# A change to a kernel

A Trainium2 kernel in Tile. Each change is traced through the code before it is run; then its result is given, and at the end why.

## The inputs

From the reference program:

~~~python
D_MODEL = 1024
BATCH = 1
SEQ = 512
DEPTH = 1
POOL_WINDOWS = (2, 4, 8, 16)
POOL_GROUPS = len(POOL_WINDOWS)
POOL_GROUP_W = 128
POOL_W = POOL_GROUPS * POOL_GROUP_W
N_HEADS = 8
HEAD_DIM = 64
N_KV_GROUPS = 2
HEADS_PER_GROUP = N_HEADS // N_KV_GROUPS
ATTN_W = N_HEADS * HEAD_DIM
KV_W = N_KV_GROUPS * HEAD_DIM
N_KV_SLOTS = 6
N_NSA_BRANCHES = 3
CMP_BLOCK = 32
CMP_STRIDE = 16
CMP_HIDDEN = 128
SEL_BLOCK = 64
N_SELECT = 16
WINDOW = 512
QUERY_CHUNK = 16
ROPE_THETA = 500000.0
ROT_DIM = HEAD_DIM // 4
N_MERGE = 2
D_FF = 2816
CONV_WIDTH = 3
IN_W = POOL_W + ATTN_W + N_KV_SLOTS * KV_W + N_HEADS * N_NSA_BRANCHES + N_MERGE * D_MODEL
RMS_EPS = 1e-6
NEG_INF = -1e30
SEL_FORCE = 1e9
kernel_name = "hybrid_pool_nsa_convffn"
_drawn_inputs = setup_inputs
def setup_inputs(seed: int = 0) -> dict:
    key = jax.random.key(seed)
    ks = jax.random.split(key, 20)
    f32 = jnp.float32
    def nrm(k, shape, s):
        return jax.random.normal(k, shape, f32) * s
    x = jax.random.normal(ks[0], (BATCH, SEQ, D_MODEL), f32)
    offsets = jax.random.randint(ks[1], (BATCH, 1), 0, 4096, dtype=jnp.int32)
    positions = (jnp.arange(SEQ, dtype=jnp.int32)[None, :] + offsets).astype(jnp.int32)
    return {
        "x": x,
        "positions": positions,
        "mix_norm_g": 1.0 + nrm(ks[2], (DEPTH, D_MODEL), 0.05),
        "w_in": nrm(ks[3], (DEPTH, D_MODEL, IN_W), D_MODEL ** -0.5),
        "q_norm_g": 1.0 + nrm(ks[4], (DEPTH, HEAD_DIM), 0.05),
        "k_norm_g": 1.0 + nrm(ks[5], (DEPTH, 3, HEAD_DIM), 0.05),
        "cmp_pe": nrm(ks[6], (DEPTH, 2, CMP_BLOCK, HEAD_DIM), 0.1),
        "cmp_w1": nrm(ks[7], (DEPTH, 2, CMP_BLOCK, HEAD_DIM, CMP_HIDDEN), (CMP_BLOCK * HEAD_DIM) ** -0.5),
        "cmp_w2": nrm(ks[8], (DEPTH, 2, CMP_HIDDEN, HEAD_DIM), CMP_HIDDEN ** -0.5),
        "pool_w": nrm(ks[9], (DEPTH, POOL_GROUPS, POOL_GROUP_W, POOL_GROUP_W), POOL_GROUP_W ** -0.5),
        "pool_scale": 1.0 + nrm(ks[10], (DEPTH, POOL_W), 0.1),
        "w_pool_out": nrm(ks[11], (DEPTH, POOL_W, D_MODEL), POOL_W ** -0.5),
        "w_nsa_out": nrm(ks[12], (DEPTH, ATTN_W, D_MODEL), ATTN_W ** -0.5),
        "w_out": nrm(ks[13], (DEPTH, D_MODEL, D_MODEL), D_MODEL ** -0.5),
        "ffn_norm_g": 1.0 + nrm(ks[14], (DEPTH, D_MODEL), 0.05),
        "w_up": nrm(ks[15], (DEPTH, D_MODEL, 2 * D_FF), D_MODEL ** -0.5),
        "conv_w": nrm(ks[16], (DEPTH, CONV_WIDTH, D_FF), CONV_WIDTH ** -0.5),
        "conv_b": nrm(ks[17], (DEPTH, D_FF), 0.01),
        "w_down": nrm(ks[18], (DEPTH, D_FF, D_MODEL), D_FF ** -0.5),
    }
def setup_inputs(seed=0):
    import zlib
    import numpy as np
    out = dict(_drawn_inputs(seed))
    spreads = {}
    factors = {'q_norm_g': 8.0, 'k_norm_g': 8.0, 'cmp_pe': 4.043, 'conv_b': 8.0}
    for name, (base, spread) in spreads.items():
        noise = np.random.default_rng([zlib.crc32(name.encode()), seed]).standard_normal(out[name].shape)
        drawn = base * np.exp(spread * noise) if base else spread * noise
        out[name] = jnp.asarray(drawn.astype(out[name].dtype))
    for name, factor in factors.items():
        out[name] = (out[name] * factor).astype(out[name].dtype)
    return out
~~~

## The kernel

This version passes the check below. Parts that the changes do not touch are left out, as marked.

~~~python
import math
from contextlib import ExitStack, contextmanager
import concourse.bass as bass
import concourse.tile as tile
from concourse import mybir
from concourse._compat import with_exitstack
F32 = mybir.dt.float32
F32R = mybir.dt.float32r
I32 = mybir.dt.int32
AF = mybir.ActivationFunctionType
ALU = mybir.AluOpType
AX = mybir.AxisListType.X
P = 128
T = 512
NT = 4
D = 1024
KD = 8
H = 8
DH = 64
NB = 31
FF = 2816
KF = 22
# ... lines 23 to 33 left out
for _n, _w in (("mixg", 8), ("ffng", 8), ("pscale", 4), ("convw", 66), ("convb", 22),
# ... lines 35 to 40 left out
for _n, _w in (("ident", 128), ("cmask", 128), ("valid", 4), ("recip", 64), ("inv", 8), ("mask", 512)):
    CST[_n] = (_o, _o + _w)
    _o += _w
NCST = CST["mask"][0]
# ... lines 45 to 50 stand in the diff
FILL = {f: (0, 0, 0, 0) for f in range(22)}
FILL.update({f: (0, 1, 0, 0) for f in range(3, 22)})
FILL[3] = (0, 4, 0, 0)
FILL.update({f: (0, 1, 1, 0) for f in range(8, 17)})
FILL.update({20: (0, 0, 0, 0), 21: (0, 0, 0, 0)})
# ... lines 56 to 61 left out
LANDS = (1.0, 1.0, 1.5, 1.5, 2.0, 2.0)
# ... lines 63 to 65 left out
def _span(x):
    ap = [list(v) for v in x.ap]
# ... lines 68 to 76 left out
def _cols(x):
    n = 1
    for _, c in list(x.ap)[1:]:
        n *= c
# ... lines 81 to 87 stand in the diff
        self.deps, self.succ, self.allocs, self.tiles = set(), [], [], set()
        self.due, self.port = 0.0, False
class Engine:
    def __init__(self, plan, name):
        self.plan, self.name = plan, name
    def __getattr__(self, method):
        def call(*a, **kw):
            self.plan.note(self.name, method, a, kw)
        return call
class Plan:
    OUT = ("out", "accum_out", "ap")
    FIFO = ("wraw", "whi", "wlo")
    def __init__(self, nc, found):
        self.found, self.made, self.slot = found, [], {}
        self.real = {"PE": nc.tensor, "ACT": nc.scalar, "DVE": nc.vector, "POOL": nc.gpsimd, "SP": nc.sync}
        self.engines = [Engine(self, n) for n in ("PE", "ACT", "DVE", "POOL", "SP")]
        self.ops, self.tag, self.writes, self.reads, self.users = [], {}, {}, {}, {}
        self.caps, self.rank, self.count, self.psum, self.early = {}, {}, {}, set(), {}
        self.fine = set()
        self.stream, self.open, self.after = "m", None, []
        self.span, self.lead, self.base = [0, 0], LEAD, BASE
    def tile(self, pool, shape, dt, name, tag, bufs, psum=False):
        if self.found:
            if tag not in self.caps:
                for i in range(bufs):
                    pool.tile(self.found[2][tag, i], dt, name=tag, tag="%s.%d" % (tag, i), bufs=1)
            at = self.found[1][len(self.made)]
            t = pool.tile(list(shape), dt, name=name, tag="%s.%d" % (tag, at), bufs=1)
        else:
            t = pool.tile(list(shape), dt, name=name, tag=tag, bufs=bufs)
        n = t.tensor.name
        self.made.append((n, list(shape)))
        self.tag[n] = tag
        self.caps[tag] = bufs
        self.users[n] = []
        self.rank[n] = self.count.get(tag, 0)
        self.count[tag] = self.rank[n] + 1
        if psum:
            self.psum.add(n)
        return t
# ... lines 128 to 133 left out
    def unit(self):
        self.open = "new"
        yield
        self.open = None
    @contextmanager
    def behind(self, *ops):
        old, self.after = self.after, list(ops)
        yield
        self.after = old
    def last(self):
        return self.ops[-1]
    def note(self, eng, method, a, kw):
# ... lines 146 to 158 left out
        ins = [v for v in a[1:] if hasattr(v, "tensor")]
        ins += [v for k, v in kw.items() if k not in self.OUT and hasattr(v, "tensor")]
        op.calls.append((method, a, kw))
        cost, tail, land = self.price(eng, method, outs, ins, a, kw)
        op.cost += cost
        op.port |= eng == "POOL" and method[:6] == "tensor" or eng == "DVE" and not any(
            x.tensor.name in self.psum for x in ins)
        op.tail = tail
        op.land = max(op.land, land)
        if kw.get("accum_op") is not None:
            ins.append(outs[0])
        for x, w in [(x, False) for x in ins] + [(x, True) for x in outs]:
            n = x.tensor.name
            if n not in self.tag:
                continue
            r = (0, 999, 0, 1 << 30) if n in self.psum and n not in self.fine else _span(x)
# ... lines 175 to 185 stand in the diff
    def price(self, eng, method, outs, ins, a, kw):
        n = max(_cols(x) for x in outs + ins)
        if method == "dma_start":
            x = outs[0]
            size = x.ap[0][1] * _cols(x) * 4 if hasattr(x, "ap") else 0
            return (0.87 if eng == "POOL" else 0.45), 0.0, size * (1.75 if kw.get("accum_op") is not None else 1.0)
        if eng == "PE":
# ... lines 193 to 214 stand in the diff
    def run(self, key, reserve, land, rate=RATE, extra=EXTRA, fixed=None):
        ops = self.ops
# ... lines 217 to 223 stand in the diff
        port, now, line = [0.0, ""], [0.0], [0]
        queue = {e: [] for e in engs}
        count = dict.fromkeys(engs, 0)
# ... lines 227 to 233 stand in the diff
                pool[o.eng].append(o)
        at = dict.fromkeys(heads, 0)
        done = {"m": 0.0, "f": 0.0}
        total = {s: sum(o.cost for o in l if s == "f" or self.span[0] <= o.i <= self.span[1]) for s, l in heads.items()}
        order = []
        def finish(o):
            for n in o.tiles:
                left[n] -= 1
                if not left[n]:
# ... lines 243 to 249 stand in the diff
            while True:
                act = [l for l in queue.values() if l and l[0][0] <= now[0]]
                t = min((l[0][0] for l in queue.values() if l and l[0][0] > now[0]), default=1e18)
                head = None
                if act:
                    l = min(act, key=lambda l: l[0][1])
# ... lines 256 to 262 left out
                if head:
                    o = head.pop(0)[2]
                    o.fin = t + land + (extra if o.eng == "POOL" else 0.0)
                    finish(o)
                    return True
# ... lines 268 to 273 stand in the diff
                if fixed:
                    past = [x[0] for x in f if x[1:] == slot[n]]
                    if not past:
                        return None
                    t = max(t, past[0])
                    continue
                if g in nxt and self.rank[n] != nxt[g] or n in self.early and self.early[n] != line[0]:
                    return None
                if len(f) < k + (0 if g != "pg" else ahead if n in self.early else reserve if o.stream == "f" else 0):
                    return None
                t = max(t, min(f)[0] if k == 1 else sorted(f)[k - 1][0])
            return max(t, clock[o.eng], port[0] if o.port and o.eng != port[1] else 0.0)
        def pick(e):
            if fixed:
# ... lines 288 to 308 left out
        while len(order) < len(ops):
# ... lines 310 to 316 left out
            if best is None:
                raise RuntimeError("no order found: %d of %d" % (len(order), len(ops)))
            w, o = best
            o.start = w
            clock[o.eng] = w + o.cost
            if o.port:
                port[:] = [w + o.cost, o.eng]
            o.fin = w + o.cost + o.tail
            if o.land:
                queue[o.eng].append([w + o.cost + 0.7, o.land / rate, o])
            count[o.eng] += 1
            if o.eng == "PE":
                at[o.stream] += 1
                if o.stream == "f" or self.span[0] <= o.i <= self.span[1]:
                    done[o.stream] += o.cost / total[o.stream]
# ... lines 332 to 337 stand in the diff
                slot[n] = past[1:]
                f.remove(past)
                for u in self.users.get(past[1], ()):
                    u.hand.append(o)
                if g in nxt:
# ... lines 343 to 348 stand in the diff
        settle(1e17)
        while settle(1e17):
            pass
        self.slot = slot
        return order, max(clock.values())
    def dues(self, order):
        lost, end, due = 0.0, 0.0, {}
        for o in order:
            if o.eng == "PE":
# ... lines 358 to 368 stand in the diff
                o.tiles.add(n)
        for o in self.ops:
            for d in o.deps:
                self.ops[d].succ.append(o)
        key = [float(o.i) for o in self.ops]
        best = None
        for i in range(tries):
            order, _ = self.run(key, reserve, LANDS[i % len(LANDS)])
            self.dues(order)
            key = [o.due for o in self.ops]
            fixed = {e: [o for o in order if o.eng == e] for e in ("PE", "ACT", "DVE", "POOL", "SP")}
            spans = sum(self.run(key, 0, *trial, fixed)[1] for trial in TRIALS)
            if best is None or spans < best[0]:
                best = (spans, [o.i for o in order], self.slot)
        size, at = {}, {n: x[1] for n, x in best[2].items()}
# ... lines 384 to 397 left out
def hybrid_layer(ctx: ExitStack, tc: tile.TileContext, found, first, xT, pos, par, cst, poolw, w1, wa, wb, wf,
                 wpo, wno, wout, wup, wdn, wdz, out):
    nc = tc.nc
    pl = Plan(nc, found)
    PE, ACT, DVE, POOL, SP = pl.engines
    sb = ctx.enter_context(tc.tile_pool(name="sb", bufs=1))
    ps = ctx.enter_context(tc.tile_pool(name="ps", bufs=1, space=bass.MemoryType.PSUM, reuse_waits="tile"))
    dr = ctx.enter_context(tc.tile_pool(name="dr", bufs=1, space=bass.MemoryType.DRAM))
# ... lines 406 to 408 left out
    def page(name, shape=(P, T), dt=F32):
        return pl.tile(sb, shape, dt, name, "pg", PAGES)
    def soon(name, dt=F32):
        t = page(name, dt=dt)
        pl.early[t.tensor.name] = len(pl.early)
        return t
    def keep(name, shape, dt=F32, bufs=1):
        return pl.tile(sb, shape, dt, name, "t_" + name, bufs)
    def bank(tag, shape=(P, T)):
        return pl.tile(ps, shape, F32, tag, tag, {"mm": 2, "tr": 3, "av": 1, "sc": 1}[tag], psum=True)
    def split(dst_hi, dst_lo, src, scale=None):
        if scale is None:
            ACT.activation(dst_hi, src, AF.Copy)
            DVE.tensor_sub(dst_lo, src, f32(dst_hi))
        else:
            ACT.activation(dst_hi, src, AF.Copy, scale=scale)
            DVE.scalar_tensor_tensor(dst_lo, src, scale, f32(dst_hi), op0=ALU.mult, op1=ALU.subtract)
    def split_by_dma(hi, lo, x):
        ACT.activation(lo, x, AF.Copy, scale=-1.0)
        POOL.dma_start(lo, x, accum_op=ALU.add)
        ACT.activation(hi, x, AF.Copy)
    def ring(name, dt=F32):
        return pl.tile(sb, (P, 1024), dt, name, name, RINGS[name])
    def weights(ap, width, lo="d"):
        raw, hi, low = ring("wraw"), ring("whi", F32R), ring("wlo", F32R)
        SP.dma_start(raw[:, :width], ap)
        if lo == "d":
            ACT.activation(low[:, :width], raw[:, :width], AF.Copy, scale=-1.0)
            POOL.dma_start(low[:, :width], raw[:, :width], accum_op=ALU.add)
            ACT.activation(hi[:, :width], raw[:, :width], AF.Copy)
        else:
            if lo == "w":
                DVE.tensor_copy(hi[:, :width], raw[:, :width])
            else:
                ACT.activation(hi[:, :width], raw[:, :width], AF.Copy)
            DVE.tensor_sub(low[:, :width], raw[:, :width], f32(hi[:, :width]))
# ... lines 445 to 450 stand in the diff
            c = slice((k - koff) * P, (k - koff + 1) * P)
            with pl.unit():
                PE.matmul(pt, wh[:, c], xh[k], start=(k == first), stop=False)
                PE.matmul(pt, wh[:, c], xl[k], start=False, stop=False)
                PE.matmul(pt, wl[:, c], xh[k], start=False, stop=(k == nk - 1))
    def rsqrt(dst, v, tmp):
        y, a = dst, tmp
        DVE.tensor_copy(a, v.bitcast(I32))
        DVE.tensor_scalar(y.bitcast(I32), a, -0.5, 1597463007.0, op0=ALU.mult, op1=ALU.add)
        for _ in range(3):
            DVE.scalar_tensor_tensor(a, y, -0.5, y, op0=ALU.mult, op1=ALU.mult)
            DVE.tensor_mul(a, a, v)
            DVE.scalar_tensor_tensor(y, a, 1.5, y, op0=ALU.add, op1=ALU.mult)
# ... lines 464 to 471 left out
    def R(n):
        return pr[:, PAR[n][0]:PAR[n][1]]
    ident = C("ident")
    cmask = keep("mask", (P, T))
    mask = cmask.rearrange("p (a b) -> p a b", a=NT)
# ... lines 477 to 482 left out
    mixg = x0[:, 0:8]
# ... lines 484 to 488 left out
    pt = bank("mm")
    for i in range(8):
        PE.matmul(pt[:, 0:P], ones, ones, start=(i == 0), stop=(i == 7))
    xr, xh, xl = [None] * KD, [None] * KD, [None] * KD
# ... lines 493 to 500 left out
    def round_a(k):
        wh, wl = wak[k]
# ... lines 503 to 516 left out
    rb = keep("rb", (P, T))
    def norm_rstd(acc_tile, dst, tag):
        pt = bank(tag)
# ... lines 520 to 529 left out
        pt = bank(tag)
# ... lines 531 to 539 left out
        xh[k], xl[k] = page("xh", dt=F32R), page("xl", dt=F32R)
# ... lines 541 to 607 left out
    vv, gates = [None] * NT, keep("gates", (P, NT, 24))
    bw = []
    for c, (k0, k1) in enumerate(((0, 3), (3, 6), (6, 8))):
# ... lines 611 to 617 left out
    for t in range(NT):
        pt = bank("mm")
        tk = slice(t * P, (t + 1) * P)
        for k in range(KD):
            wh, wl = bw[k]
# ... lines 623 to 633 left out
        vv[t] = v
    b_done = pl.last()
    vg = keep("vg", (P, 2, 2, NT, 2))
    DVE.tensor_scalar(gates, gates, 1.0, 0.5, op0=ALU.add, op1=ALU.mult)
# ... lines 638 to 661 left out
    pl.span = [pl.last().i, 0]
    QT, KT = {}, {}
# ... lines 664 to 667 left out
    def qk_transpose(t):
        pt, pk = bank("tr", (P, 4, P)), bank("tr", (P, 2, P))
# ... lines 670 to 678 left out
        for g in range(2):
# ... lines 680 to 682 left out
            k0, k1 = (KT[s, a, g][:, j] for s in range(2))
# ... lines 684 to 695 left out
    def feature(i, hi, lo):
        wh, wl = weights(flat(wf[i]), 1024)
        pt = bank("mm")
# ... lines 699 to 701 left out
    gpy, thn = [None] * 8, [None] * 8
    tdr = [pl.tile(dr, (P, T), F32, "tdr", "tdr", 8) for _ in range(8)]
    gdr = [pl.tile(dr, (P, T), F32, "gdr", "gdr", 8) for _ in range(8)]
# ... lines 705 to 707 left out
    with pl.on("f"):
# ... lines 709 to 738 left out
        def gate(lst, f, base):
            pt = feature(base + f, xh, xl)
            lst[f] = page("th")
            DVE.tensor_mul(lst[f], pt, rb)
            ACT.activation(lst[f], lst[f], AF.Tanh, scale=0.5)
            if lst is thn:
                SP.dma_start(tdr[f], thn[f])
        def mix(gi):
            hi, lo = pooled[gi]
            pt = bank("mm")
            with pl.unit():
                PE.matmul(pt, pwh[:, gi], hi, start=True, stop=False)
                PE.matmul(pt, pwh[:, gi], lo, start=False, stop=False)
                PE.matmul(pt, pwl[:, gi], hi, start=False, stop=True)
            yh_, yl_ = page("yph", dt=F32R), page("ypl", dt=F32R)
            split(yh_, yl_, pt, pscale[:, gi:gi + 1])
            yph.append(yh_)
            ypl.append(yl_)
        def pool_out(c):
            wh, wl = weights(wpo[c].rearrange("p a k n -> p (a k n)"), 1024)
            for f in (2 * c, 2 * c + 1):
                o = (f % 2) * 512
                pt = bank("mm")
# ... lines 762 to 773 stand in the diff
            SP.dma_start(pw, poolw)
        split(pwh, pwl, pw)
        pool_in(0)
        gate(thn, 7, 14)
        pool_in(1)
        mix(0)
        gate(gpy, 0, 6)
        pool_in(2)
        mix(1)
        gate(gpy, 1, 6)
        pool_in(3)
        mix(2)
        gate(gpy, 2, 6)
# ... lines 787 to 799 left out
    for i in range(2):
# ... lines 801 to 809 left out
        pt = bank("tr")
# ... lines 811 to 818 left out
        pt = bank("tr")
# ... lines 820 to 824 left out
        th = keep("hth", (P, 2, NB), bufs=2)
# ... lines 826 to 845 left out
    ks = keep("kcsp", (64, 2, 2, DH), F32R)
# ... lines 847 to 849 left out
    vst = keep("vst", (P, 2, 2, P), F32R)
# ... lines 851 to 862 left out
        pt = bank("tr")
# ... lines 864 to 869 left out
    PTc = {g: pl.tile(sb, (P, 2, T), F32R, "ptc", "ptc", 1) for g in range(2)}
# ... lines 871 to 874 left out
        pt = bank("tr", (P, NT, 2, 2, 32))
# ... lines 876 to 891 left out
        ACT.activation(e, e, AF.Exp, scale=-1.0)
# ... lines 893 to 910 left out
    def scores(h, i):
        g, hh = divmod(h, 4)
        n = i + 1
        pt = bank("sc", (P, 4, 2, P)) if n > 2 else bank("tr", (P, 2, 2, P))
# ... lines 915 to 929 left out
        for b in range(2):
            ACT.activation(pp[b], pp[b], AF.Exp, bias=sm[:, 0, b:b + 1], scale=-1.0,
                           accum_out=sm[:, 1, b:b + 1])
# ... lines 933 to 952 left out
        for (b, r), pt in zip(parts, pts):
            hi, lo = PZ[b] if r == 2 else (pl.tile(sb, (P, T), F32R, "pt", "pt", 6) for _ in range(2))
# ... lines 955 to 979 left out
    def av_out(h):
# ... lines 981 to 986 left out
        ACT.activation(tmp[0:64], o[64:128], AF.Copy)
        DVE.tensor_add(x[c * 64:(c + 1) * 64], o[0:64], tmp[0:64])
        if c == 1:
            split(Oh[h // 2], Ol[h // 2], x)
# ... lines 991 to 996 left out
    cmp_softmax(0)
    scores(0, 3)
    extra = {(0, 1): lambda: cmp_transpose(0)}
# ... lines 1000 to 1005 stand in the diff
                scores(h + 1, i)
        steps = (lambda: nxt(3), lambda: transposes(h, (0, 0), (0, 1), (0, 2)), lambda: nxt(2), lambda: None,
                 lambda: nxt(1), lambda: transposes(h, (1, 0), (1, 1), (1, 2)),
                 lambda: av(h, 0), lambda: nxt(0), lambda: av(h, 1), lambda: av_out(h))
        for si, step in enumerate(steps):
# ... lines 1011 to 1016 stand in the diff
    def any_bank():
        turn[0] += 1
        return bank(("mm", "tr", "tr", "mm", "tr", "av")[turn[0] % 6])
    H2 = T // 2
    LO, HI = slice(0, H2), slice(H2, T)
    def sums_of(b1, b2):
        ta, tb = page("ta"), page("tb")
        DVE.tensor_sub(ta[:, :H2], b1[:, :H2], b1[:, H2:])
        DVE.scalar_tensor_tensor(ta[:, H2:], ta[:, :H2], -1.0, b2[:, H2:], op0=ALU.mult, op1=ALU.subtract)
        DVE.tensor_sub(tb[:, :H2], b2[:, H2:], b1[:, H2:])
        DVE.scalar_tensor_tensor(tb[:, H2:], ta[:, H2:], -1.0, b2[:, :H2], op0=ALU.mult, op1=ALU.subtract)
        return ta, tb
# ... lines 1029 to 1038 stand in the diff
                    PE.matmul(back(bank_[:, :H2]), w[:, c], back(x(k)), start=k0 and k == 0 and j == 0,
                              stop=k == nk - 1 and j == 2, skip_group_check=True)
    def raws(w, row, first, second, when):
        r1, r2 = soon("r1")[:, :w], soon("r2")[:, :w]
        with pl.behind(*when):
# ... lines 1044 to 1070 stand in the diff
            lo, hi = soon("sl", F32R)[:, :w], soon("sh", F32R)[:, :w]
            split_by_dma(hi, lo, x)
            return hi, lo
        if pre:
            a11, a12 = pair(), pair()
            split(*a11, rl)
            split(*a12, rh)
        else:
            a1 = ring("whi", F32R)[:, :2 * w], ring("wlo", F32R)[:, :2 * w]
            split(*a1, rg)
            a11, a12 = (tuple(q[:, i * w:(i + 1) * w] for q in a1) for i in range(2))
        s3 = soon("s3")[:, :w]
        DVE.tensor_add(s3, rl, r1)
        h5 = summed(r2)
        DVE.tensor_add(r1, r1, r2)
        h3 = summed(s3)
        DVE.tensor_add(rl, rl, r1)
        h1 = summed(r1)
        h2 = pair()
        split(*h2, rl)
# ... lines 1091 to 1110 stand in the diff
            done(0, LO)
            product(by, h3, mv(3, 0), False, nk)
            add(o1, HI, by, -1)
            done(1, HI)
            product(bq, h4, mv(1, 1), False, nk)
            add(o0, HI, bq, 1)
            done(0, HI)
            def end():
                product(by, h5, mv(3, 1), False, nk)
                add(o1, LO, by, -1)
# ... lines 1121 to 1146 stand in the diff
    def take(f):
        gh[f], gl[f] = page("gh", dt=F32R), page("gl", dt=F32R)
        split(gh[f], gl[f], x2[f], ffng[:, f:f + 1])
        if f:
            sq = page("sq")
            ACT.activation(sq, x2[f], AF.Square)
# ... lines 1153 to 1173 stand in the diff
    nh, nl, th, tl = {}, {}, {}, {}
    yh, yl = [None] * KF, [None] * KF
    tt, t2 = ([x[:, 0], x[:, 1], y] for x, y in
              ((pl.tile(sb, (P, 2, T), F32R, "th", n, 1), pl.tile(sb, (P, T), F32R, "th", "t_" + m, 1))
               for n, m in (("ptc", "vst"), ("t_cst", "mask"))))
    tt.append(page("th", dt=F32R))
    t3 = [pl.tile(sb, (P, T), F32R, n, "t_" + n, 1) for n in ("oraw", "ot")]
    b11 = [[pl.tile(sb, (P, T), F32R, "nh", "pt", 6) for _ in range(2)] for _ in range(2)]
    def halves(k):
        u = [page("xb"), page("xb")]
        for x, j in zip(u, (k, k + 4)):
            DVE.scalar_tensor_tensor(x, x2[j], ffng[:, j:j + 1], rb, op0=ALU.mult, op1=ALU.mult)
        c = slice((k % 2) * H2, (k % 2 + 1) * H2)
# ... lines 1187 to 1197 left out
        ACT.activation(t, pg, AF.Identity, scale=convw[:, f, 2:3], bias=convb[:, f:f + 1])
# ... lines 1199 to 1204 left out
    def split_y(f, y):
# ... lines 1206 to 1213 left out
        if f > LAST:
            k = (f - LAST) // 2
            for i, x in enumerate(sums_of(ylast[f - 1], y)):
                zh[k, i], zl[k, i] = page("zh", dt=F32R), page("zl", dt=F32R)
                split(zh[k, i], zl[k, i], x)
    def movy(i, half):
        c = slice(half * H2, (half + 1) * H2)
        if i < 2:
            return tuple((lambda k, q=q: q[LAST + 2 * k + i][:, c]) for q in (yh, yl))
        return tuple((lambda k, q=q: q[k, i - 2][:, c]) for q in (zh, zl))
    def up_plain(f):
        pts = []
        for s in range(2):
            wh, wl = weights(flat(wup[f, s]), 1024, "v" if f in DIRECT else "d")
            pt = any_bank()
# ... lines 1229 to 1235 stand in the diff
            if f == 0 and s == 0:
                norm_rstd(acc, rstd2, "tr")
        pg, pv = pts
        y, g = page("y"), page("fg")
        DVE.tensor_mul(g, pg, rb)
        t = conv(f, g, g)
        DVE.tensor_mul(y, pv, rb)
        DVE.tensor_mul(y, y, t)
        split_y(f, y)
    def mov(i, half):
        if i == 0:
            return (lambda k: nh[k]), (lambda k: nl[k])
        if i == 1:
            return tuple((lambda k, q=q: q[k + 4][:, half * H2:(half + 1) * H2]) for q in (nh, nl))
        return tuple((lambda k, q=q: q[k, i - 2][:, half * H2:(half + 1) * H2]) for q in (th, tl))
    held, fills = [], []
# ... lines 1252 to 1255 left out
        for _ in range(n):
            if fills:
                fills.pop(0)(free)
    def dn_group(g):
# ... lines 1260 to 1264 left out
        def part(pt, c, a, k0, k1):
            wh, wl = box[c]
            s = slice(a * n * P, (a + 1) * n * P)
            mm3(pt, wh[:, s], wl[:, s], yh, yl, a0 + k0, a0 + k1, koff=a0, nk=a1, first=a0)
        def one(c, a, free):
            if a == 0:
                load(c)
            pt = any_bank() if free else bank("sc", (P, 2, T))[:, 0]
            part(pt, c, a, 0, n)
            DVE.tensor_add(x2[2 * c + a], pt, x2[2 * c + a])
        def both(free):
            load(0)
            pts = any_bank(), any_bank()
            for k0, k1 in ((0, n - 1), (n - 1, n)):
                for a in range(2):
                    part(pts[a], 0, a, k0, k1)
            for a in range(2):
                DVE.tensor_add(x2[a], pts[a], x2[a])
        if g == 0:
            fills.extend((both, lambda free: None))
        for c in range(g == 0, 4):
# ... lines 1286 to 1292 stand in the diff
        g, y = page("fg"), page("y")
        product(bx, a11, mov(0, 0), True)
        begun.append(pl.last())
        ACT.activation(by[:, :H2], bx[:, :H2], AF.Copy)
        more = list(held)
        del held[:]
        if more:
            more[0]()
        fill(n1, f == PLAIN)
        product(by, h2, mov(2, 1), False)
        ACT.activation(u2, by[:, :H2], AF.Copy)
        if more:
            more[1]()
# ... lines 1306 to 1313 left out
        def end1():
            product(by, h5, mov(3, 1), False)
            DVE.tensor_copy(y[:, :H2], by[:, :H2])
        def end2():
            product(bq, h4, mov(1, 1), False)
            DVE.tensor_add(g[:, H2:], bq[:, :H2], u2)
            t = conv(f, g, g)
            DVE.scalar_tensor_tensor(y, y, -1.0, t, op0=ALU.mult, op1=ALU.mult)
            split_y(f, y)
        held.extend((end1, end2))
    for f in range(KF):
# ... lines 1325 to 1327 left out
        if f < PLAIN:
# ... lines 1329 to 1337 left out
    def put(f, c):
        if f > 5:
            SP.dma_start(out[f, :, c], x2[f][:, c])
        elif c == (LO if f % 2 else HI):
# ... lines 1342 to 1348 stand in the diff
        return pl.search(TRIES, RESERVE)
    pl.emit()
_INS = ["first", "xT", "pos", "par", "cst", "poolw", "w1", "wa", "wb", "wf", "wpo", "wno", "wout", "wup", "wdn", "wdz"]
def _layout(x, positions, mix_norm_g, w_in, q_norm_g, k_norm_g, cmp_pe, cmp_w1, cmp_w2, pool_w,
# ... lines 1353 to 1357 left out
    A["xT"] = x.T.reshape(KD, P, T)
    A["first"] = np.concatenate([f(mix_norm_g)[0].reshape(KD, P).T, A["xT"][0]], axis=1)
    p = f(positions)[0]
    cpos = np.zeros(P, p.dtype)
    idx = np.minimum(16 * np.arange(32) + 31, T - 1)
# ... lines 1363 to 1381 left out
    mask = np.zeros((P, NT, P), np.float32)
# ... lines 1383 to 1405 left out
    A["wf"] = np.concatenate([tiles(kv[:, 0]), tiles(kv[:, 1]), tiles(w_in[:, :512]),
                              tiles(w_in[:, 1816:])])
    for n_, w in (("wpo", w_pool_out), ("wno", w_nsa_out)):
        A[n_] = tiles(f(w)[0]).reshape(4, 2, P, 4, P).transpose(0, 2, 1, 3, 4)
    A["wout"] = tiles(f(w_out)[0])
    A["wup"] = tiles(f(w_up)[0]).reshape(2, KF, P, KD, P).transpose(1, 0, 2, 3, 4)
# ... lines 1412 to 1416 left out
def kernel(**inputs):
# ... lines 1418 to 1424 left out
    for _ in range(2):
        nc = _bacc.Bacc("TRN2", target_bir_lowering=False, num_devices=1)
        args = [nc.dram_tensor(n, a.shape, _mybir.dt.from_np(a.dtype), kind="ExternalInput").ap()
                for n, a in arrays.items()]
        args.append(nc.dram_tensor("out", (KD, P, T), F32, kind="ExternalOutput").ap())
# ... lines 1430 to 1432 left out
    got = r.results[0]["out"].reshape(D, T).T
    return _np.ascontiguousarray(got)[None]
~~~

## The check

Each version is built for the chip and then run in the instruction-level simulator with its race detector on. The run must end, and the outputs must be finite and agree with the reference within bounds. A version can fail by a data race, a semaphore race, a deadlock, NaN or inf, wrong values, a read of memory that it has not written, or a refusal by the build. The simulator fills memory that was never written with NaN and refuses most reads of bytes that still belong to an earlier tile. Tile gives a tile its slot at its first write; tiles of one tag take their slots in the order in which the code first writes them, while other ready work may be reordered; a deadlock over slots is found when the kernel is built. The race detector takes semaphore waits and drains, with what follows from them, as order. Queue order serves between TensorE's matmuls and transposes, except in the row-tile case below; on another engine it does not order a compute instruction's write after an earlier compute instruction's read, whatever the distance. It also counts as data races, when nothing orders them, two engines on one PSUM bank and 32-partition quadrant, reads included; two matmuls from different row tiles of one tiling mode into one bank and quadrant; and two Pool instructions in which different Q7 cores both read or both write the same 16 partitions, the cores being counted from each operand's start partition. A wait on an engine's compute instruction covers its earlier compute instructions. Most reads of SBUF or PSUM bytes last written under another tensor's name are refused, padding included.

## Change 1, to the kernel above

~~~diff
--- before.py
+++ after.py
@@ -45,6 +45,8 @@
 PAGES = 56
 RINGS = {"wraw": 3, "whi": 3, "wlo": 3}
 PLAIN = 3
+LATE = ((0, 1), (4, 5))
+WPLAIN = 1
 DIRECT = (0, 1, 3)
 GROUPS = (0, 3, 7, 11, 14)
 AT = (3, 8, 12, 16)
@@ -81,7 +83,7 @@
     return n
 class Op:
     __slots__ = ("i", "eng", "calls", "cost", "tail", "land", "deps", "succ", "allocs", "tiles", "stream", "left",
-                 "ready", "start", "fin", "due", "hand", "port")
+                 "ready", "start", "fin", "due", "hand", "port", "lined")
     def __init__(self, i, eng, stream):
         self.i, self.eng, self.stream = i, eng, stream
         self.calls, self.cost, self.tail, self.land = [], 0.0, 0.0, 0
@@ -175,11 +177,10 @@
             past = list(self.writes.get(n, ()))
             if w:
                 past += self.reads.get(n, ())
-            for o, q in past:
-                if o is not op and r[0] < q[1] and q[0] < r[1] and r[2] < q[3] and q[2] < r[3]:
-                    op.deps.add(o.i)
+            met = [o for o, q in past if r[0] < q[1] and q[0] < r[1] and r[2] < q[3] and q[2] < r[3]]
+            op.deps.update(o.i for o in met if o is not op)
             (self.writes if w else self.reads).setdefault(n, []).append((op, r))
-            if not self.users[n]:
+            if not met and n not in op.allocs:
                 op.allocs.append(n)
             if op not in self.users[n][-1:]:
                 self.users[n].append(op)
@@ -193,22 +194,23 @@
             n = _cols(a[2])
             c = max(n / 2250.0 + (0.005 if n < 300 else 0.0), 0.109)
             return c * (2 if method == "matmul" and a[1].dtype == F32 else 1), 0.17, 0
+        few = sum(_cols(x) == 1 for x in ins)
         if eng == "ACT":
-            c = 0.19 + n * 0.000835
-            if any(_cols(x) == 1 for x in ins):
-                c += 0.09
-            if kw.get("accum_out") is not None:
-                c += 0.19
+            c = 0.19 + n * 0.00085 + 0.095 * few
             if a[2] in (AF.Sin,):
                 c += 1.28
-            return c, 0.0, 0
+            if kw.get("accum_out") is not None:
+                return 0.30 + n * 0.0008, 0.2, 0
+            over = 0.115 if any(x.tensor.name in self.psum for x in ins) else 0.1
+            return c - over, over, 0
         if eng == "DVE":
             wide = [x for x in ins if _cols(x) > 1]
-            if method == "tensor_tensor_reduce":
-                return 0.24 + n * 0.00105, 0.0, 0
+            c = 0.155 + 0.06 * few
             if len(wide) > 1 or method == "tensor_reduce" or any(x.tensor.name in self.psum for x in wide):
-                return 0.15 + n * (0.00105 if method != "scalar_tensor_tensor" else 0.00114), 0.0, 0
-            return 0.2 + n * 0.00054, 0.0, 0
+                c += n * 0.00105
+            else:
+                c += n * 0.00054
+            return c - 0.085, 0.085, 0
         if method == "memset":
             return 0.1 + n * 0.0008, 0.0, 0
         return 0.12 + n * 0.0023, 0.0, 0
@@ -217,7 +219,7 @@
         ahead = 0 if fixed else AHEAD
         engs = ("PE", "ACT", "DVE", "POOL", "SP")
         free = {t: [(0.0, "", i) for i in range(c)] for t, c in self.caps.items()}
-        slot = self.slot if fixed else {}
+        slot, got = self.slot if fixed else {}, set()
         nxt = {t: 0 for t in self.FIFO}
         left = {n: len(u) for n, u in self.users.items()}
         clock = dict.fromkeys(engs, 0.0)
@@ -227,7 +229,7 @@
         pool = {e: [] for e in engs}
         heads = {}
         for o in ops:
-            o.left, o.ready, o.start, o.hand = len(o.deps), 0.0, None, []
+            o.left, o.ready, o.start, o.hand, o.lined = len(o.deps), 0.0, None, [], False
             if o.eng == "PE":
                 heads.setdefault(o.stream, []).append(o)
             elif not o.left:
@@ -243,7 +245,7 @@
                     free[self.tag[n]].append((max(u.fin for u in self.users[n]) + 0.06, n, slot[n][1]))
             for s in o.succ:
                 s.left -= 1
-                s.ready = max(s.ready, o.start + o.cost if s.eng == o.eng and not o.land else o.fin + 0.06)
+                s.ready = max(s.ready, o.fin + 0.06 if s.eng != o.eng or o.land else o.start + o.cost if o.eng == "PE" else o.fin + 0.035)
                 if not s.left and s.eng != "PE":
                     pool[s.eng].append(s)
         def settle(limit):
@@ -268,6 +270,8 @@
         def when(o):
             t, seen = o.ready, {}
             for n in o.allocs:
+                if n in got:
+                    continue
                 g = self.tag[n]
                 seen[g] = k = seen.get(g, 0) + 1
                 f = free[g]
@@ -332,6 +336,9 @@
             else:
                 pool[o.eng].remove(o)
             for n in o.allocs:
+                if n in got:
+                    continue
+                got.add(n)
                 g = self.tag[n]
                 f = free[g]
                 past = [x for x in f if x[1:] == slot[n]][0] if fixed else min(f)
@@ -343,6 +350,7 @@
                     nxt[g] += 1
                 if n in self.early:
                     line[0] += 1
+                    o.lined = True
             order.append(o)
             if not o.land:
                 finish(o)
@@ -358,11 +366,16 @@
                 lost += max(0.0, o.start - end)
                 end = o.start + o.cost
                 due[o.i] = o.start - lost + self.base
+        line = 1e9
         for o in reversed(order):
             d = due.get(o.i, 1e9)
+            if o.lined:
+                d = min(d, line)
             for s in o.succ + o.hand:
                 d = min(d, s.due - 0.06 - (o.fin - o.start))
             o.due = d
+            if o.lined:
+                line = d
     def search(self, tries, reserve):
         for n, u in self.users.items():
             for o in u:
@@ -445,6 +458,13 @@
         return hi, low
     def flat(ap):
         return ap.rearrange("p k n -> p (k n)")
+    def mm3_by(order, pt, wh, wl, xh, xl):
+        for j, k in enumerate(order):
+            c = slice(k * P, (k + 1) * P)
+            with pl.unit():
+                PE.matmul(pt, wh[:, c], xh[k], start=(j == 0), stop=False)
+                PE.matmul(pt, wh[:, c], xl[k], start=False, stop=False)
+                PE.matmul(pt, wl[:, c], xh[k], start=False, stop=(j == len(order) - 1))
     def mm3(pt, wh, wl, xh, xl, k0, k1, koff=0, nk=None, first=0):
         nk = k1 if nk is None else nk
         for k in range(k0, k1):
@@ -762,12 +782,8 @@
                 mm3(pt, wh[:, o:o + 512], wl[:, o:o + 512], yph, ypl, 0, 4)
                 DVE.scalar_tensor_tensor(gpy[f], gpy[f], 1.0, pt, op0=ALU.add, op1=ALU.mult)
                 SP.dma_start(gdr[f], gpy[f])
-        gate(thn, 0, 14)
-        gate(thn, 1, 14)
         gate(thn, 2, 14)
         gate(thn, 3, 14)
-        gate(thn, 4, 14)
-        gate(thn, 5, 14)
         gate(thn, 6, 14)
         pw = page("pw", (P, 4, P))
         with pl.behind(turned[1]):
@@ -1000,6 +1016,7 @@
     extra[4, 0] = lambda: cmp_transpose(1)
     extra.update({(1, 2 + 4 * r): (lambda r=r: cmp_scores(1, r)) for r in range(2)})
     extra[2, 4] = lambda: cmp_softmax(1)
+    marks = []
     for h in range(H):
         def nxt(i):
             if h + 1 < H:
@@ -1011,6 +1028,7 @@
             step()
             if (h, si) in extra:
                 extra[h, si]()
+            marks.append(pl.last())
     tail = pl.last()
     pl.span[1] = tail.i
     turn = [0]
@@ -1029,10 +1047,10 @@
     def back(x):
         n = x.ap[1][1]
         return bass.AP(tensor=x.tensor, offset=x.offset + n - 1, ap=[list(x.ap[0]), [-1, n]])
-    def product(bank_, a, b, k0, nk=4):
+    def product(bank_, a, b, k0, nk=4, ks=None):
         ah, al = a
         bh, bl = b
-        for k in range(nk):
+        for k in ks or range(nk):
             c = slice(k * P, (k + 1) * P)
             with pl.unit():
                 for j, (w, x) in enumerate(((ah, bh), (ah, bl), (al, bh))):
@@ -1044,27 +1062,35 @@
             SP.dma_start(r1, first)
             SP.dma_start(r2, second)
         return w, row, r1, r2
-    def raws_of(i):
-        if i < KF:
-            return raws(512, flat(wup[i, 0]), flat(wup[i, 1, :, 0:4]), flat(wup[i, 1, :, 4:8]), begun[-1:])
-        i -= KF
-        if i < 4:
-            return raws(512, flat(wdz[2 * i]), flat(wdz[2 * i + 1, :, 0:4]), flat(wdz[2 * i + 1, :, 4:8]), begun[-1:])
+    SEQ = ([("g", i) for i in range(len(LATE))] + [("o", p) for p in range(WPLAIN, 4)] + [("u", f) for f in range(PLAIN, KF)] + [("d", p) for p in range(4)])
+    def raws_of(key, sooner=0):
+        kind, i = key
+        when = begun[-1 - sooner:][:1]
+        if kind == "o":
+            return raws(512, flat(wout[i]), flat(wout[i + 4, :, 0:4]), flat(wout[i + 4, :, 4:8]), when)
+        if kind == "g":
+            a, b = (wf[14 + f] for f in LATE[i])
+            return raws(512, flat(a), flat(b[:, 0:4]), flat(b[:, 4:8]), when)
+        if kind == "u":
+            return raws(512, flat(wup[i, 0]), flat(wup[i, 1, :, 0:4]), flat(wup[i, 1, :, 4:8]), when)
+        return raws(512, flat(wdz[2 * i]), flat(wdz[2 * i + 1, :, 0:4]), flat(wdz[2 * i + 1, :, 4:8]), when)
     ahead = []
-    def seven(i, pre=False):
+    def seven(key, pre=False):
         if not ahead:
-            ahead.append(raws_of(i))
+            ahead.append(raws_of(key))
         w, row, r1, r2 = ahead.pop()
         if pre:
             rl, rh = soon("ra"), soon("rb")
-            with pl.behind(tail):
+            with pl.behind(*begun[-1:]):
                 SP.dma_start(rl, row[:, :w])
                 SP.dma_start(rh, row[:, w:])
         else:
             rg = ring("wraw")[:, :2 * w]
             SP.dma_start(rg, row)
             rl, rh = rg[:, :w], rg[:, w:]
-        ahead.append(raws_of(i + 1))
+        n = SEQ.index(key) + 1
+        if n < len(SEQ):
+            ahead.append(raws_of(SEQ[n], {"g": 3, "o": 3}.get(key[0], 0)))
         def pair():
             return soon("sh", F32R)[:, :w], soon("sl", F32R)[:, :w]
         def summed(x):
@@ -1091,20 +1117,31 @@
         DVE.tensor_add(rh, rh, rl)
         h4 = summed(rh)
         return [a11, a12, h1, h2, h3, h4, h5]
-    def seven_into(o0, o1, w, mv, nk, done, last):
+    def seven_into(o0, o1, w, mv, nk, done, last, scale=None):
         a11, a12, h1, h2, h3, h4, h5 = w
         bx, by = any_bank(), any_bank()
         def add(o, half, b, c):
+            if scale:
+                DVE.scalar_tensor_tensor(o[:, half], b[:, :H2], c * scale, o[:, half], op0=ALU.mult, op1=ALU.add)
+                return
             (DVE.tensor_add if c > 0 else DVE.tensor_sub)(o[:, half], o[:, half], b[:, :H2])
         product(bx, a11, mv(0, 0), True, nk)
+        if scale:
+            begun.append(pl.last())
         ACT.activation(by[:, :H2], bx[:, :H2], AF.Copy)
         if last:
             last()
         def rest():
             bq = any_bank()
-            product(bq, h1, mv(2, 0), True, nk)
-            add(o1, HI, bq, -1)
-            product(by, h2, mv(2, 1), False, nk)
+            if last or scale:
+                product(bq, h1, mv(2, 0), True, nk)
+                add(o1, HI, bq, -1)
+                product(by, h2, mv(2, 1), False, nk)
+            else:
+                for ks in (range(nk - 1), (nk - 1,)):
+                    product(bq, h1, mv(2, 0), True, nk, ks)
+                    product(by, h2, mv(2, 1), False, nk, ks)
+                add(o1, HI, bq, -1)
             add(o0, HI, by, 1)
             product(bx, a12, mv(1, 0), False, nk)
             add(o0, LO, bx, 1)
@@ -1121,26 +1158,118 @@
                 done(1, LO)
             return end
         return rest()
-    mh, ml, nots = [None] * KD, [None] * KD, []
-    for c in (0, 2, 1, 3):
-        wh, wl = weights(wno[c].rearrange("p a k n -> p (a k n)"), 1024, "v")
+    def homes():
+        l = [pl.tile(sb, (P, T), F32R, "zs", "pt", 6) for _ in range(6)]
+        for n in ("ptc", "t_cst"):
+            x = pl.tile(sb, (P, 2, T), F32R, "zs", n, 1)
+            l += [x[:, 0], x[:, 1]]
+        l += [pl.tile(sb, (P, T), F32R, "zs", "t_" + n, 1) for n in ("vst", "mask", "oraw", "ot")]
+        return l + [page("zs", dt=F32R) for _ in range(2)]
+    mixg = R("mixg")
+    begun, pre = [marks[-20]], {}
+    spare = homes()
+    wx = {}
+    for k in range(4):
+        u = [page("xu"), page("xu")]
+        for x, j in zip(u, (k, k + 4)):
+            with pl.behind(marks[-20]):
+                SP.dma_start(x, xT[j])
+            if k < 4:
+                ACT.activation(x, x, AF.Copy, scale=mixg[:, j:j + 1])
+            else:
+                DVE.tensor_scalar_mul(x, x, mixg[:, j:j + 1])
+        for i, x in enumerate(sums_of(*u)):
+            wx[k, i] = spare.pop(0), spare.pop(0)
+            with pl.behind(tail):
+                (split)(*wx[k, i], x)
+    def movx(i, half):
+        c = slice(half * H2, (half + 1) * H2)
+        if i < 2:
+            return tuple((lambda k, q=q: q[k + 4 * i][:, c]) for q in (xh, xl))
+        return tuple((lambda k, j=j: wx[k, i - 2][j][:, c]) for j in range(2))
+    gheld = []
+    def gate_pair(i):
+        a11, a12, h1, h2, h3, h4, h5 = seven(("g", i), False)
+        bx, by, bq = any_bank(), any_bank(), any_bank()
+        half = page("u1")
+        u2, u3 = half[:, :H2], half[:, H2:]
+        g, y = (page("th") for _ in range(2))
+        thn[LATE[i][0]], thn[LATE[i][1]] = g, y
+        product(bx, a11, movx(0, 0), True)
+        begun.append(pl.last())
+        ACT.activation(by[:, :H2], bx[:, :H2], AF.Copy)
+        more = list(gheld)
+        del gheld[:]
+        if more:
+            more[0]()
+        else:
+            product(bq, h1, movx(2, 0), True)
+        product(by, h2, movx(2, 1), False)
+        ACT.activation(u2, by[:, :H2], AF.Copy)
+        if more:
+            more[1]()
+            product(bq, h1, movx(2, 0), True)
+        product(bx, a12, movx(1, 0), False)
+        DVE.tensor_mul(g[:, LO], bx[:, :H2], rb[:, LO])
+        product(by, h3, movx(3, 0), False)
+        ACT.activation(u3, by[:, :H2], AF.Copy)
+        DVE.tensor_add(y[:, HI], bq[:, :H2], u3)
+        DVE.tensor_mul(y[:, HI], y[:, HI], rb[:, HI])
+        def end1():
+            product(by, h5, movx(3, 1), False)
+            DVE.tensor_mul(y[:, LO], by[:, :H2], rb[:, LO])
+            ACT.activation(y, y, AF.Tanh, scale=-0.5)
+        def end2():
+            product(bq, h4, movx(1, 1), False)
+            DVE.tensor_add(g[:, HI], bq[:, :H2], u2)
+            DVE.tensor_mul(g[:, HI], g[:, HI], rb[:, HI])
+            ACT.activation(g, g, AF.Tanh, scale=0.5)
+        gheld.extend((end1, end2))
+    turn[0] = 1
+    for i in range(len(LATE)):
+        gate_pair(i)
+    tail = pl.last()
+    mh, ml, nots, ms = [None] * KD, [None] * KD, [], {}
+    zs, zl_ = {}, {}
+    spare = homes()
+    def m_sums(k):
+        for i, x in enumerate(sums_of(ms[k], ms[k + 4])):
+            zs[k, i], zl_[k, i] = spare.pop(0), spare.pop(0)
+            (split_by_dma if False else split)(zs[k, i], zl_[k, i], x)
+    if 1 and WPLAIN < 4:
+        pre["o", WPLAIN] = seven(("o", WPLAIN), True)
+    for ci, c in enumerate((0, 2, 1, 3)):
+        wh, wl = weights(wno[c].rearrange("p a k n -> p (a k n)"), 1024, "vvvv"[ci])
         for f in (2 * c, 2 * c + 1):
             o = (f % 2) * 512
             pt = any_bank()
             mm3(pt, wh[:, o:o + 512], wl[:, o:o + 512], Oh, Ol, 0, 4)
+            if gheld:
+                gheld.pop(0)()
             nots.append(pl.last())
-            m = page("tn")
-            with pl.behind(tail):
-                SP.dma_start(m, tdr[f])
+            m = ms[f] = thn[f] if f in sum(LATE, ()) else page("tn")
+            with pl.behind(marks[-30] if f in (0, 1, 4, 5) else tail):
+                if f not in sum(LATE, ()):
+                    SP.dma_start(m, tdr[f])
             DVE.scalar_tensor_tensor(m, m, 1.0, pt, op0=ALU.add, op1=ALU.mult)
-            gp = page("gp")
-            with pl.behind(tail):
-                SP.dma_start(gp, gdr[f])
-            DVE.tensor_add(m, m, gp)
+            if f in ():
+                POOL.dma_start(m, gdr[f], accum_op=ALU.add)
+            else:
+                gp = page("gp")
+                with pl.behind(tail):
+                    SP.dma_start(gp, gdr[f])
+                DVE.tensor_add(m, m, gp)
             mh[f], ml[f] = page("mh", dt=F32R), page("ml", dt=F32R)
-            split(mh[f], ml[f], m)
+            (split_by_dma if f in () else split)(mh[f], ml[f], m)
+            if f > 3 and WPLAIN < 4:
+                m_sums(f - 4)
             if len(nots) > 2:
                 tail = nots[-3]
+    def movm(i, half):
+        c = slice(half * H2, (half + 1) * H2)
+        if i < 2:
+            return tuple((lambda k, q=q: q[k + 4 * i][:, c]) for q in (mh, ml))
+        return tuple((lambda k, q=q: q[k, i - 2][:, c]) for q in (zs, zl_))
     x2, gh, gl = [None] * KD, [None] * KD, [None] * KD
     acc = page("acc")
     ffng = R("ffng")
@@ -1153,21 +1282,34 @@
             DVE.tensor_add(acc, acc, sq)
         else:
             ACT.activation(acc, x2[f], AF.Square)
-    begun, pre = [], {}
+    late = None
     for p in range(4):
-        if p == 2:
-            begun.append(tail)
-            pre[PLAIN] = seven(PLAIN, True)
+        if p == 2 and WPLAIN == 4:
+            pre["u", PLAIN] = seven(("u", PLAIN), True)
         for f in (p, p + 4):
             x2[f] = pl.tile(sb, (P, T), F32, "x2", "pp", 10)
-            with pl.behind(tail):
+            with pl.behind(begun[-min(len(begun), 2)]):
                 SP.dma_start(x2[f], xT[f])
-            wh, wl = weights(flat(wout[f]), 1024, "v")
+            if p >= WPLAIN:
+                continue
+            wh, wl = weights(flat(wout[f]), 1024, "vv"[f > 3])
             pt = any_bank()
-            mm3(pt, wh, wl, mh, ml, 0, KD)
+            mm3_by((0, 1, 4, 5, 2, 3, 6, 7), pt, wh, wl, mh, ml)
             tail = pl.last()
+            begun.append(tail)
             DVE.scalar_tensor_tensor(x2[f], pt, 0.5, x2[f], op0=ALU.mult, op1=ALU.add)
             take(f)
+        if p >= WPLAIN:
+            def done(i, c, p=p):
+                if c == (HI, LO)[i]:
+                    take(p + 4 * i)
+            w7 = pre.pop(("o", p), None) or seven(("o", p), False)
+            if p == 3:
+                pre["u", PLAIN] = seven(("u", PLAIN), True)
+            late = seven_into(x2[p], x2[p + 4], w7, movm, 4, done, late, 0.5)
+            tail = pl.last()
+    if late:
+        late()
     turn[0] = 17
     rstd2 = keep("rstd", (P, NT))
     convb = R("convb")
@@ -1229,7 +1371,10 @@
             if f == 0 and s == 1:
                 mm3(pt, wh, wl, gh, gl, 0, 5, nk=KD)
                 bcast_rstd(rstd2, rb, "tr")
-            mm3(pt, wh, wl, gh, gl, 5 if f == 0 and s == 1 else 0, KD)
+            if f == 0 and s == 0:
+                mm3_by((0, 1, 2, 4, 5, 6, 3, 7), pt, wh, wl, gh, gl)
+            else:
+                mm3(pt, wh, wl, gh, gl, 5 if f == 0 and s == 1 else 0, KD)
             pts.append(pt)
             if s == 0:
                 begun.append(pl.last())
@@ -1286,7 +1431,7 @@
             for a in range(2):
                 fills.append(lambda free, c=c, a=a: one(c, a, free))
     def up_fast(f, n1, n2, n3):
-        a11, a12, h1, h2, h3, h4, h5 = pre.get(f) or seven(f)
+        a11, a12, h1, h2, h3, h4, h5 = pre.get(("u", f)) or seven(("u", f))
         bx, by, bq = any_bank(), any_bank(), any_bank()
         half = [page("u1")]
         u2, u3 = half[0][:, :H2], half[0][:, H2:]
@@ -1342,7 +1487,7 @@
             SP.dma_start(out[f], x2[f])
     last = None
     for p in range(4):
-        w7 = seven(KF + p)
+        w7 = seven(("d", p))
         last = seven_into(x2[2 * p], x2[2 * p + 1], w7, movy, 4, lambda i, c, p=p: put(2 * p + i, c), last)
     last()
     if found is None:
~~~

### Trace

1. Hunks in order.
 - Constants `LATE`, `WPLAIN`.
 - `Op` gains `lined`. `note` lists a tile in `allocs` whenever an access meets no earlier overlapping one. `price` gets new costs. `run` gains `got` and a 0.035 same-engine delay. `dues` chains lined ops.
 - New `mm3_by`. Four gates (0, 1, 4, 5) leave the f stream. `marks` is collected. `product` takes `ks`.
 - `raws_of`/`seven` are keyed by `SEQ`. `seven_into` gains `scale` and a split order.
 - New `homes()` (tags pt, ptc, t_cst, t_vst, t_mask, t_oraw, t_ot, pg), the `wx` sums and `gate_pair`. The wno loop also builds `zs`.
 - The wout pairs 1..3 go through `seven_into`. Matmul orders, `pre` keys and `d` keys change.

2. `note`: can `met` lose a dependency? `op.deps.update(o.i for o in met if o is not op)` uses the same overlap test as before. A later writer of a fresh region now carries the tile in `allocs`, and `if n in got: continue` prevents a second slot being taken. A second region writer scheduled first therefore takes the slot itself. Read-modify ops meet earlier writers as before. Dependencies are unchanged; the allocation is only fuller.

3. `price`, `dues` and the 0.035 change the modelled times only, hence the order and slots that `search` chooses. Semaphores are generated from the dataflow, so a different order is a different schedule, not a lost wait. The `lined` backward pass sets `line = d` on lined ops only, which leaves deadlines finite or 1e9.

4. `SEQ` walk. Its entries are g0, g1, o1, o2, o3, u3..u21, d0..d3.
 - `seven(("g",0))` finds `ahead` empty, makes g0's raws, pops them, appends g1's. `seven(("g",1))` pops g1 and appends o1.
 - `pre["o", 1] = seven(("o",1), True)` pops o1 and appends o2.
 - p=1 uses `pre.pop`. p=2 pops o2 and appends o3. p=3 pops o3, appends u3, then `pre["u",3]` pops u3 and appends u4.
 - `up_fast(3)` takes `pre`, f=4 pops u4, f=21 appends d0, and d3 has n == len(SEQ), so nothing is appended.
 - No raws pair is mismatched. `begun[-1 - sooner:][:1]` with one entry and sooner 3 gives that entry, so it is never empty.

5. Weight blocks. `raws(w,row,first,second)` takes output a as row and output b in k halves 0..3 and 4..7. "g" passes `wf[14 + f]` for f=0,1 then 4,5, matching `gate(thn, f, 14)`. "o" passes `wout[i]`, `wout[i+4]`, matching `seven_into(x2[p], x2[p + 4], ...)`. These agree.

6. Moving operands. `movx(0)` reads `xh[k]`, `movx(1)` reads `xh[k+4]`, and sums come from `sums_of(u_k, u_{k+4})`, as `halves` pairs k and k+4. wx needs 4 x 2 x 2 = 16 tiles; `homes()` returns 6+2+2+4+2 = 16. zs also needs 16. The f order is 0,1,4,5,2,3,6,7; `m_sums(f - 4)` at f=4 needs ms[0] and ms[4], at f=6 ms[2] and ms[6]; all exist by then.

7. Gate algebra against `seven_into`. There o1 HI gets -bq(h1) and -by(after h3), and o1 LO gets -by(after h5). In `gate_pair` y HI = bq + u3 and y LO = by, so y is the negative, and `AF.Tanh, scale=-0.5` restores the sign. g LO = bx after a12; g HI = bq after h4 + u2 after h2, as `up_fast` has it. `u2` is copied before h3 adds to by, and bq is read for y before `end2` adds h4. Values agree, and `rb` multiplies all four halves once.

8. PSUM bits. `ACT.activation(by[:, :H2], bx[:, :H2], AF.Copy)` seeds a bank that is then accumulated with start=False. The Trainium skill's PSUM page says an engine write leaves `has_written` alone, and that a matmul without first_mm overwrites where the bit is clear. Were columns 0..255 of by's bank set by its last matmul user?
 - turn is 1 before the gates: g0 takes 2 tr, 3 mm, 4 tr; g1 takes 5 av, 6 mm, 7 tr. by is mm both times. The f stream's gate and pool_out banks are mm with 512 columns, so the bits are set.
 - wno uses turns 8..15, p=0 uses 16 and 17. p=1: bx 18 mm, by 19 tr, bq 20 tr. p=2: 21 mm, 22 tr, 23 av. p=3: 24 mm, 25 tr, 26 tr. by is tr. Since attention, tr was used at 2, 4, 7 (256 columns) and 8, 10, 13, 14, 16 (512). With three slots picked by `min(f)`, oldest free time first, every slot has been rewritten. Bits set.
 - up phase: turn is reset to 17 as before, and by of f=3 is tr at 25 after tr users 19, 20 and 22 of 512 columns. A bank with partial columns, as `norm_rstd` may use, is freed early and taken again by one of these.

9. `ks`: `range(nk - 1)` then `(nk - 1,)`. start needs k == 0, so the second call accumulates; stop comes at k=3. bq and by alternate in different banks. This branch runs only when `last or scale` is false, that is d with p=0, and the add of bq follows both.

10. Banks at the pair overlap: g0 holds by (mm) and bq (tr), g1 takes av, mm, tr; mm 2 and tr 3 suffice. g1's `end1` and `end2` run after f=0 and f=1 in wno, whose banks at turns 8 (tr) and 9 (mm) can use those g0 released. thn[5] is final after f=0 and thn[4] after f=1, before the use at f=4 and f=5.

11. DRAM: `tdr` is written for 2, 3, 6, 7 by `gate`; the loads are issued only `if f not in sum(LATE, ())`, which is {0,1,4,5}. No unwritten read. Four `tdr` tiles are now created with no user, so `slot` has no entry for them; whether lines 384 to 397 need one is left out, undecided.

12. Reused homes. t_cst, t_mask, ptc and the rest are now taken right after attention instead of at the up phase. Is the old content read later? `ident = C("ident")` may sit in the constants tile, and `bcast_rstd(rstd2, rb, "tr")` runs later; its body (lines 520 to 539) and the tile behind t_cst are left out. If it still read that tile, `search` would find no order. The printed lines do not show such a read. The second `homes()` waits on wx, whose last PE reads are in g1's `end1`, ahead of `m_sums(0)` in program order.

13. `mixg = R("mixg")`: PAR lists ("mixg", 8), and the packing is left out. `AF.Copy` with a [P,1] scale is the form `split` already takes. The xT reload is multiplied by mixg as a plain [P,1] operand.

14. The scaled add: `scalar_tensor_tensor(o, b, c * scale, o, mult, add)` gives o + 0.5b or o - 0.5b, with one PSUM tensor input and one SBUF, legal on VectorE. `done` calls take at (0,HI) and (1,LO), each output's last half. The final `late()` runs before the norm. `take(0)` initialises acc at p=0.

15. `mm3_by` orders (0,1,4,5,2,3,6,7) and (0,1,2,4,5,6,3,7) each cover eight k, start at j=0 and stop at the last.

16. Weighing. No fault follows from the printed lines. Remaining risks: a slot deadlock found by `search` (56 pages now also carrying xh/xl later, or the t_cst reuse), and the unused tdr tiles. The riskiest new access is the by seed in `gate_pair`, closed by mm's full-width f-stream users before it. The forecast is a pass.

Verdict before the run: it passes the check (chance of passing: 76 in 100).

### Result

The version passed the check. It also gave the right result on a Trainium2 chip.

## Why change 1 passed

A near version deadlocked:

~~~text
DeadlockException: Deadlock detected!
Tile tb_1704 (needed by I-7905, InstTensorScalarPtr from kernel.py::399) is waiting for a slot of tag 'pg.40' of pool 'sb' (bufs=1); all of that tag's slots are held by ta_1703.
Tile r1_1768 (needed by I-8046, InstDMACopy from kernel.py::399) is waiting for a slot of tag 'pg.23' of pool 'sb' (bufs=1); all of that tag's slots are held by sh_1716.
If the tiles on a line above must be live at the same time, raise bufs= for their tag or give some of them another tag.
  line 1564, in kernel: with _tile.TileContext(nc) as tc:
~~~

From that version to this one (the hunks that bear on the fault; 5 others are left out):

~~~diff
--- before.py
+++ after.py
@@ -178,9 +178,8 @@
             if w:
                 past += self.reads.get(n, ())
-            for o, q in past:
-                if o is not op and r[0] < q[1] and q[0] < r[1] and r[2] < q[3] and q[2] < r[3]:
-                    op.deps.add(o.i)
+            met = [o for o, q in past if r[0] < q[1] and q[0] < r[1] and r[2] < q[3] and q[2] < r[3]]
+            op.deps.update(o.i for o in met if o is not op)
             (self.writes if w else self.reads).setdefault(n, []).append((op, r))
-            if not self.users[n]:
+            if not met and n not in op.allocs:
                 op.allocs.append(n)
             if op not in self.users[n][-1:]:
@@ -221,5 +220,5 @@
         engs = ("PE", "ACT", "DVE", "POOL", "SP")
         free = {t: [(0.0, "", i) for i in range(c)] for t, c in self.caps.items()}
-        slot = self.slot if fixed else {}
+        slot, got = self.slot if fixed else {}, set()
         nxt = {t: 0 for t in self.FIFO}
         left = {n: len(u) for n, u in self.users.items()}
@@ -272,4 +271,6 @@
             t, seen = o.ready, {}
             for n in o.allocs:
+                if n in got:
+                    continue
                 g = self.tag[n]
                 seen[g] = k = seen.get(g, 0) + 1
@@ -336,4 +337,7 @@
                 pool[o.eng].remove(o)
             for n in o.allocs:
+                if n in got:
+                    continue
+                got.add(n)
                 g = self.tag[n]
                 f = free[g]
~~~

The tightest place is `sums_of`, whose `tb` is written in two separate halves. `tb[:, :H2]` reads only b1 and b2; `tb[:, H2:]` reads `ta[:, H2:]`. Neither depends on the other, so either may come first in the chosen order.

In the near version `if not self.users[n]` listed the tile in `allocs` only for the first user in program order, the low half. If the high half was ordered first, the model had no slot taken for `tb`. It could count `ta` released after its readers and give `tb` that same slot.

The message fits: tb_1704 waits, at an InstTensorScalarPtr (likely the `scalar_tensor_tensor` writing `tb[:, H2:]`), for pg.40, held by ta_1703, which that instruction reads. The line on r1_1768 and pg.23 is likely a consequence. No program was built.

The rule, from the stated check: Tile gives a slot at the first write in emitted order. `if not met and n not in op.allocs` lists every writer of a fresh region, and `got.add(n)` takes the slot once, at whichever comes first. With `tb`'s slot taken while `ta` is still live, the two cannot share.

The earlier passing kernel had the same `sums_of` and the old test; likely its chosen order wrote the low half first. Other orders were not run.

The trace in hindsight. Step 2 decided it: "A second region writer scheduled first therefore takes the slot itself" is the right mechanism, though it was filed as a dependency check and never tied to `sums_of` or to a deadlock. Step 16 then left slot deadlock open and named the seed of `by` as the riskiest access instead.

The recounts hold: 16 homes against 16 tiles, turns 2 to 26, and the `SEQ` walk.

Steps 11, 12 and 13 rested on left-out lines; step 8's bank reuse rested on the modelled slot choice. The pass settles, for the built schedule, the four unused `tdr` tiles, the early reuse of t_cst and the slot deadlock. The chip run separately gave the right result there.

To carry over. When a planner fixes slots before Tile does, check that a tile written in independent parts takes its slot at whichever part is ordered first, especially where one part reads a tile that the plan may release early.
